# A change to a kernel

A Trainium2 kernel in raw Bass. Each change is traced through the code before it is run; then its result is given, and at the end why.

## The inputs

From the reference program:

~~~python
D_MODEL = 2048
BATCH = 1
SEQ = 256
DEPTH = 2
N_EVEN = (DEPTH + 1) // 2
N_ODD = DEPTH // 2
EPS = 1e-6
ROPE_THETA = 10000.0
Q_BLOCK = 128
A_HEADS = 8
A_HALF_DIM = 64
A_V_DIM = 2 * A_HALF_DIM
A_WIDTH = A_HEADS * A_V_DIM
B_HEADS = 8
B_HEAD_DIM = 128
B_WIDTH = B_HEADS * B_HEAD_DIM
AB_IN = 3 * A_WIDTH + 3 * B_WIDTH
AB_OUT = A_WIDTH + B_WIDTH
C_Q_HEADS = 32
C_KV_HEADS = 4
C_HEAD_DIM = 64
WINDOW = 128
C_KV_WIDTH = C_KV_HEADS * C_HEAD_DIM
C_OUT = C_Q_HEADS * C_HEAD_DIM
C_IN = C_OUT + 2 * C_KV_WIDTH
D_FF = 4 * D_MODEL
kernel_name = 'hybrid_diffattn_stickbreak_swa_sink_trunk'
_drawn_inputs = setup_inputs
def setup_inputs(seed: int = 0) -> dict:
    key = jax.random.key(seed)
    ks = jax.random.split(key, 16)
    f32 = jnp.float32
    def nrm(k, shape, scale):
        return jax.random.normal(k, shape, f32) * scale
    return {
        'x': nrm(ks[0], (BATCH, SEQ, D_MODEL), 1.0),
        'positions': jnp.tile(jnp.arange(SEQ, dtype=jnp.int32)[None, :], (BATCH, 1)),
        'norm_mix': 1.0 + nrm(ks[1], (DEPTH, D_MODEL), 0.02),
        'norm_mlp': 1.0 + nrm(ks[2], (DEPTH, D_MODEL), 0.02),
        'norm_final': 1.0 + nrm(ks[3], (D_MODEL,), 0.02),
        'w_in_ab': nrm(ks[4], (N_EVEN, D_MODEL, AB_IN), D_MODEL ** -0.5),
        'w_out_ab': nrm(ks[5], (N_EVEN, AB_OUT, D_MODEL), AB_OUT ** -0.5),
        'lambda_q1': nrm(ks[6], (N_EVEN, A_HALF_DIM), 0.1),
        'lambda_k1': nrm(ks[7], (N_EVEN, A_HALF_DIM), 0.1),
        'lambda_q2': nrm(ks[8], (N_EVEN, A_HALF_DIM), 0.1),
        'lambda_k2': nrm(ks[9], (N_EVEN, A_HALF_DIM), 0.1),
        'diff_subln': 1.0 + nrm(ks[10], (N_EVEN, A_V_DIM), 0.02),
        'w_in_c': nrm(ks[11], (N_ODD, D_MODEL, C_IN), D_MODEL ** -0.5),
        'w_out_c': nrm(ks[12], (N_ODD, C_OUT, D_MODEL), C_OUT ** -0.5),
        'sinks': nrm(ks[13], (N_ODD, C_Q_HEADS), 1.0),
        'w_up': nrm(ks[14], (DEPTH, D_MODEL, D_FF), D_MODEL ** -0.5),
        'w_down': nrm(ks[15], (DEPTH, D_FF, D_MODEL), D_FF ** -0.5),
    }
def setup_inputs(seed=0):
    import zlib
    import numpy as np
    out = dict(_drawn_inputs(seed))
    spreads = {}
    factors = {'norm_final': 2.947,
     'lambda_q1': 4.097,
     'lambda_k2': 8.0,
     'diff_subln': 4.701,
     'sinks': 3.525}
    for name, (base, spread) in spreads.items():
        noise = np.random.default_rng([zlib.crc32(name.encode()), seed]).standard_normal(out[name].shape)
        drawn = base * np.exp(spread * noise) if base else spread * noise
        out[name] = __import__('jax').numpy.asarray(drawn.astype(out[name].dtype))
    for name, factor in factors.items():
        out[name] = (out[name] * factor).astype(out[name].dtype)
    return out
~~~

## The kernel

This version passes the check below. Parts that the changes do not touch are left out, as marked.

~~~python
from contextlib import ExitStack
import numpy as np
import concourse.bass as bass
from concourse import mybir
F32 = mybir.dt.float32
F32R = mybir.dt.float32r
I32 = mybir.dt.int32
ALU = mybir.AluOpType
ACT = mybir.ActivationFunctionType
AX_X = mybir.AxisListType.X
P = 128
D = 2048
S = 256
TB = S // P
KT = D // P
STEPS = 8
SK = KT // STEPS
LOADS = 4
LK = KT // LOADS
RING = 4
W = 512
WA = 384
NC = D // W
D_FF = 4 * D
SUPER = D_FF // D
HEADS_A, HEADS_B = 8, 8
HEADS = HEADS_A + HEADS_B
GROUPS, PAIRS = 4, 4
DH = 64
EPS = 1e-6
NEG = -1e30
LAM_INIT = 0.8 - 0.6
SCALE_A = DH ** -0.5
# ... lines 34 to 37 left out
U_C = U_MLP0 + 2 * NC * SUPER
U_OC = U_C + 1 + GROUPS
U_MLP1 = U_OC + NC
U_END = U_MLP1 + 2 * NC * SUPER
# ... lines 42 to 46 left out
T_C = T_X2 + NC
T_X3 = T_C + GROUPS
# ... lines 49 to 54 stand in the diff
        def sb(name, shape, dt=F32):
            return ctx.enter_context(nc.sbuf_tensor(name, shape, dt))
        def sem(name):
            return ctx.enter_context(nc.semaphore(name))
        x_sb = sb("x_sb", [P, TB, D])
        X_hi, X_lo = sb("X_hi", [P, KT, S], F32R), sb("X_lo", [P, KT, S], F32R)
        Y_hi, Y_lo = sb("Y_hi", [P, KT, S], F32R), sb("Y_lo", [P, KT, S], F32R)
        raw = sb("raw", [P, LOADS, LK * W])
        w_hi = sb("w_hi", [P, RING, SK * W], F32R)
        w_lo = sb("w_lo", [P, RING, SK * W], F32R)
        ident = sb("ident", [P, P])
        band = sb("band", [P, 3 * P])
        full = sb("full", [P, 3 * P])
        strict = sb("strict", [P, 3 * P])
        strict01 = sb("strict01", [P, P])
        neg_tri = sb("neg_tri", [P, P])
        neg_one = sb("neg_one", [P, P])
        norm_g = sb("norm_g", [P, 4, KT])
        lam_in = sb("lam_in", [P, 4, DH])
        lam = sb("lam", [P, 8])
        subln_s = sb("subln_s", [P, 2])
        sink_in = sb("sink_in", [P, 2 * GROUPS * PAIRS])
        sink8 = sb("sink8", [P, GROUPS * PAIRS, 4])
        half_pow = sb("half_pow", [P, 2])
        pos_i = sb("pos_i", [P, TB], I32)
        pos_f = sb("pos_f", [P, TB])
        inv_freq = sb("inv_freq", [P, DH // 2])
        ang = sb("ang", [P, TB, DH // 2])
        turns_i = sb("turns_i", [P, TB, DH // 2], I32)
        turns_f = sb("turns_f", [P, TB, DH // 2])
        cos = sb("cos", [P, TB, DH // 2])
        sin = sb("sin", [P, TB, DH // 2])
        nsin = sb("nsin", [P, TB, DH // 2])
        ss = sb("ss", [P, 5, TB, NC])
        ms = sb("ms", [P, 5, TB])
        rstd = sb("rstd", [P, 5, TB])
        junk = sb("junk", [P, TB, W])
        junk2 = sb("junk2", [P, TB, P])
        proj = sb("proj", [P, 2, TB * W])
        rot = sb("rot", [P, TB * W])
        rot2 = sb("rot2", [P, TB * W])
# ... lines 96 to 104 left out
        krot = sb("krot", [P, TB, GROUPS * DH])
# ... lines 106 to 112 stand in the diff
        d_c = [small[:, 28 + 4 * i:32 + 4 * i] for i in range(2)]
# ... lines 114 to 118 left out
        def qkv(par):
            return proj[:, par, 0:TB * WA].rearrange("p (t c) -> p t c", t=TB)
# ... lines 121 to 127 stand in the diff
        w_landed = [sem(f"w_landed{j}") for j in range(LOADS)]
        hi_ready, lo_ready = sem("hi_ready"), sem("lo_ready")
        steps_done = sem("steps_done")
        proj_ready = sem("proj_ready")
        x_added = sem("x_added")
        relu_ready = sem("relu_ready")
        hid_ready = sem("hid_ready")
        turned = sem("turned")
        turn_hi, turn_lo = sem("turn_hi"), sem("turn_lo")
        squared = sem("squared")
        stat_v, stat_ready = sem("stat_v"), sem("stat_ready")
        rope_cos = sem("rope_cos")
        rope_sin = sem("rope_sin")
        rope_ready = sem("rope_ready")
        v_ready, k_ready = sem("v_ready"), sem("k_ready")
        qkT_done, qkT_ready = sem("qkT_done"), sem("qkT_ready")
# ... lines 144 to 148 left out
        pv_done, o_ready = sem("pv_done"), sem("o_ready")
        oss_ready, ors_ready, on_ready = sem("oss_ready"), sem("ors_ready"), sem("on_ready")
        oT_done, y_hi, y_lo = sem("oT_done"), sem("y_hi"), sem("y_lo")
        soft_part, soft_done = sem("soft_part"), sem("soft_done")
        sp_part, sp_ready, zm_ready = sem("sp_part"), sem("sp_ready"), sem("zm_ready")
        w_done, wm_ready, wexp_done = sem("w_done"), sem("wm_ready"), sem("wexp_done")
        c_scores, c_max, c_m, c_d = sem("c_scores"), sem("c_max"), sem("c_m"), sem("c_d")
# ... lines 156 to 162 stand in the diff
            def load(src, first, U, wd, wait):
                for j in range(LOADS):
# ... lines 165 to 181 stand in the diff
                load(w_oab, 4 * i, U_OAB + i, W, True)
            with sp_.Fori(0, 2 * NC * SUPER) as i:
                load(w_mlp, 4 * i, U_MLP0 + i, W, True)
            with sp_.Fori(0, 1 + GROUPS) as i:
# ... lines 186 to 199 stand in the diff
                tiles = k if tiles is None else tiles
                pe.wait_ge(lo_ready, 8 * U + k + 1)
# ... lines 202 to 403 left out
            def hooks_ab(k, par, diff, old, stick, first_stick):
# ... lines 405 to 412 left out
                if diff is not None and k == 3:
                    diff_scores(diff, first=isinstance(diff, int) and diff == 0)
                if stick is not None and k == 4:
# ... lines 416 to 422 stand in the diff
            unit_ab(0, 0, first=True)
# ... lines 424 to 434 left out
            for n in range(NC):
                U, par = U_OAB + n, n % 2
                for k in range(STEPS):
                    step(U, k, par, Ys, W, (y_lo, 2 * k + 2) if n == 0 else None,
                         (proj_ready, U - 1) if n < 2 else (x_added, n - 1))
                    if n == 0:
# ... lines 441 to 452 stand in the diff
                        if n == NC:
                            inputs = (turn_lo, 2 * (T_h + NC * s) + k + 1)
                        if n in (0, 1):
                            free = (x_added, a - 1 + n)
                        elif n < NC + 2:
                            free = (relu_ready, r + n - 1)
                        else:
                            free = (x_added, a + n - NC - 1)
                        step(U, k, par, Xs if up else Ys, W, inputs, free)
                        if n == 0 and first and k == 2:
                            turn(T_in + NC - 1, x_added, a, x_sb[:, :, (NC - 1) * W:NC * W])
                        if 1 <= n <= NC and k == 3:
                            turn(T_h + NC * s + n - 1, hid_ready, r + n, wide((n - 1) % 2))
# ... lines 466 to 476 stand in the diff
                    step(U, k, 0, Xs, W, (turn_lo, 2 * T_X2 + k + 1) if first else None, free)
# ... lines 478 to 502 left out
        def _(act):
# ... lines 504 to 525 left out
            def squares(i, c, ready, value):
                act.wait_ge(ready, value)
                if i or c:
                    act.wait_ge(squared, NC * i + c)
                for t in range(TB):
                    last = act.activation(junk[:, t, :], x_sb[:, t, c * W:(c + 1) * W], ACT.Square,
                                          accum_out=ss[:, i, t, c:c + 1])
                last.then_inc(squared, 1)
            def evacuate(U, par, dst, wd, func, i, done):
                act.wait_ge(steps_done, 8 * U + 8)
                for t in range(TB):
# ... lines 537 to 554 stand in the diff
                    if not isinstance(old, int) or old > 0:
                        act.wait_ge(on_ready, old)
                    act.activation(o_sb[:, :], ps[7][:, 0:S], ACT.Copy).then_inc(o_ready, 1)
                if diff is not None and k == 2:
                    act.wait_ge(qkT_done, diff + 1)
# ... lines 560 to 575 left out
                if stick is not None and k == 2:
# ... lines 577 to 584 left out
                    act.activation(sp_a, sp_a, ACT.Exp, scale=-1.0).then_inc(soft_part, 1)
                    act.wait_ge(soft_part, 2 * j + 2)
                    act.activation(sp_a, sp_a, ACT.Ln, bias=1.0).then_inc(soft_done, 1)
                if stick is not None and k == 4:
                    act.wait_ge(wm_ready, stick - HEADS_A + 1)
                    act.wait_ge(pv_done, stick)
                    act.activation(wT, wm, ACT.Exp).then_inc(wexp_done, 1)
# ... lines 592 to 598 stand in the diff
                    act.wait_ge(pT_done, diff + 1)
# ... lines 600 to 619 stand in the diff
            unit_ab(3, 1, diff=2, old=1)
            with act.Fori(2, HEADS_A // 2) as i:
# ... lines 622 to 630 left out
            for n in range(NC):
                U = U_OAB + n
# ... lines 633 to 640 left out
            def mlp(s, U0, T_in, T_h, adds, relus, norm, first, last, very_last):
                a, r = adds + NC * s, relus + NC * s
# ... lines 643 to 648 stand in the diff
                            squares(norm, NC - 1, x_added, a)
                        if n == 0 and first and k == 3:
                            turn_high(T_in + NC - 1, 4 * (NC - 1), X_hi, norm)
                        if 1 <= n <= NC and k == 4:
                            turn_high(T_h + NC * s + n - 1, 4 * (n - 1), Y_hi)
                        if n > NC and (last or very_last) and k == 1:
# ... lines 655 to 665 stand in the diff
                    mlp(s, U0, T_in, T_h, adds, relus, norm, False, False, False)
# ... lines 667 to 683 left out
            def win_slot(k, g, old):
# ... lines 685 to 688 left out
                if k == 2:
                    act.wait_ge(qkT_done, HEADS + 1 + g)
                    act.activation(kT[:, :], ps[6][:, 0:S], ACT.Copy)
                    for b in range(2):
                        last_ = act.activation(qkT[:, b * 2 * S:(b + 1) * 2 * S], ps[(3, 7)[b]][:, :], ACT.Copy)
                    last_.then_inc(qkT_ready, 1)
                if k >= 5:
                    evac_pT(g, k - 5)
                if k >= 4:
# ... lines 698 to 703 stand in the diff
                    if first and k == 3:
# ... lines 705 to 715 stand in the diff
            with act.Fori(1, GROUPS - 1) as g:
                unit_c(U_C + 2 + g, wide(0), (g, g - 1))
            g = GROUPS - 1
            for n in range(NC):
                U = U_OC + n
                for k in range(STEPS):
# ... lines 722 to 728 left out
                    if n >= 2:
                        for c in ((0, 1) if n == 2 else (2,)):
                            if k == (0, 2, 2)[c]:
# ... lines 732 to 738 stand in the diff
                if k >= STEPS:
                    U, k = U + 1, k - STEPS
                dve.wait_ge(hi_ready, 8 * U + k + 1)
                dve.tensor_tensor(w_lo[:, k % RING, 0:SK * wd],
                                  raw[:, k // 2, (k % 2) * SK * wd:(k % 2 + 1) * SK * wd],
                                  w_hi[:, k % RING, 0:SK * wd].bitcast(F32), ALU.subtract).then_inc(lo_ready, 1)
            def turn_low(n, kt0, A, g=None):
                A_hi, A_lo = A
                for b in range(2):
                    dve.wait_ge(turn_hi, 2 * n + b + 1)
                    if g is None:
                        at = some(kt0 + 2 * b, 2)
                        last = dve.tensor_tensor(A_lo[:, at, :], ps[4 + b][:, :].rearrange("p (a b) -> p a b", a=2),
                                                 A_hi[:, at, :].bitcast(F32), ALU.subtract)
                    else:
                        for q in range(2):
                            kt = kt0 + 2 * b + q
                            last = dve.scalar_tensor_tensor(out=A_lo[:, kt, :], in0=ps[4 + b][:, q * S:(q + 1) * S],
# ... lines 757 to 760 left out
            def add(U, par, n, before, steps=STEPS):
                dve.wait_ge(steps_done, 8 * U + steps)
                if not isinstance(before, int) or before >= NC:
                    dve.wait_ge(x_added, before - NC + 1)
                for t in range(TB):
                    xc = x_sb[:, t, n * W:(n + 1) * W]
                    last = dve.tensor_tensor(xc, ps[2 * par + t][:, :], xc, ALU.add)
                last.then_inc(x_added, 1)
            def stat(i):
                dve.wait_ge(squared, NC * (i + 1))
# ... lines 771 to 821 stand in the diff
                                  cos[:, :, None, :].to_broadcast([P, TB, 2 * groups, DH // 2]),
                                  ALU.mult).then_inc(rope_cos, 1)
            def rope_sum(n, dst, tmp):
                dve.wait_ge(rope_cos, n + 1)
                dve.wait_ge(rope_sin, 2 * n + 2)
                dve.tensor_tensor(dst, dst, tmp, ALU.add).then_inc(rope_ready, 1)
# ... lines 828 to 836 left out
            def slot_ab(k, par, diff=None, old=None, stick=None, first_stick=False):
# ... lines 838 to 864 left out
                if stick is not None and k == 4:
                    dve.wait_ge(w_done, stick - HEADS_A + 1)
                    if not first_stick:
                        dve.wait_ge(wexp_done, stick - HEADS_A)
# ... lines 869 to 875 stand in the diff
                            c = 2 * m + q
                            last = dve.tensor_tensor_reduce(out=sc[:, 0, m, r], in0=ps[5 + m][:, r], in1=full[:, r],
                                                            scale=1.0, scalar=-3.0e38, op0=ALU.add, op1=ALU.max,
                                                            accum_out=mx[:, c:c + 1])
# ... lines 880 to 890 left out
                if diff is not None and k == 5:
# ... lines 892 to 903 left out
                    dve.scalar_tensor_tensor(out=p_sb[:, P:3 * P], in0=sc[:, 0, 1, P:3 * P], scalar=rs[:, 3:4],
                                             in1=p_sb[:, P:3 * P], op0=ALU.mult, op1=ALU.add).then_inc(p_ready, 1)
                if old is not None and k == 4:
                    dve.wait_ge(y_hi, old + 1)
# ... lines 908 to 927 stand in the diff
            unit_ab(2, 0, diff=1, old=0)
# ... lines 929 to 935 left out
                unit_ab(u, None, stick=u - 1)
# ... lines 937 to 948 stand in the diff
                         low=(T_X1 + n - 1, 4 * (n - 1), Xs, 1) if n > 0 else None)
            def mlp(s, U0, T_in, T_h, adds, norm, first, last, very_last):
                a = adds + NC * s
# ... lines 952 to 959 stand in the diff
                            turn_low(T_in + NC - 1, 4 * (NC - 1), Xs, norm)
                        if 1 <= n <= NC and k == 4:
# ... lines 962 to 969 stand in the diff
                    mlp(s, U0, T_in, T_h, adds, norm, False, False, False)
# ... lines 971 to 1063 left out
            added = NC + NC * SUPER
            g = GROUPS - 1
# ... lines 1066 to 1071 stand in the diff
                        if k == 6:
                            evac_pT(g, 1)
# ... lines 1074 to 1087 left out
                            add(U, 0, 0, added, 6)
                    if n >= 2:
# ... lines 1090 to 1115 stand in the diff
            for b in (0, 2):
                cols = slice(b * P, (b + 1) * P)
                keep(band[:, cols], ALU.is_ge, NEG, 1, -1)
                keep(full[:, cols], ALU.is_ge, NEG, 1, -1)
# ... lines 1120 to 1127 stand in the diff
            def rope(n, src, tmp, groups):
# ... lines 1129 to 1178 left out
            def shift(g, j):
                n = PAIRS * g + j
                pool.wait_ge(c_m, n + 1)
                for q, r in ((0, slice(0, P)), (1, slice(P, 3 * P))):
                    v = sc[:, j % 2, :, r]
                    m = M_c[j % 2].rearrange("p (e q) -> p e q", q=2)[:, :, q:q + 1]
                    last = pool.tensor_tensor(v, v, m.to_broadcast([P, 2, r.stop - r.start]), ALU.subtract)
# ... lines 1186 to 1193 left out
            rsqrt(3)
# ... lines 1195 to 1201 stand in the diff
    import concourse.bacc as bacc
# ... lines 1203 to 1209 left out
    w_in_ab, w_in_c, positions = np.asarray(w_in_ab)[0], np.asarray(w_in_c)[0], np.asarray(positions)
# ... lines 1211 to 1215 left out
    mlp = np.concatenate([up, down], axis=2).reshape(-1, D, W)
# ... lines 1217 to 1241 left out
~~~

## The check

Each version is built for the chip and then run in the instruction-level simulator with its race detector on. The run must end, and the outputs must be finite and agree with the reference within bounds. A version can fail by a data race, a semaphore race, a deadlock, NaN or inf, wrong values, a read of memory that it has not written, or a refusal by the build. The simulator fills memory that was never written with NaN and refuses most reads of bytes that still belong to an earlier tile.

## Change 1, to the kernel above

~~~diff
--- before.py
+++ after.py
@@ -49,6 +49,8 @@
 T_H1 = T_X3 + NC
 def some(start, size):
     return slice(start, start + size) if isinstance(start, int) else bass.ds(start, size)
+def stick_pv_at(head):
+    return 5 if isinstance(head, int) and head == HEADS - 1 else 6
 def trunk_kernel(nc, x, positions, norm_t, norm_final, w_ab, w_oab, w_mlp, w_c, w_oc,
                  lambdas, subln, sinks, out):
     with ExitStack() as ctx:
@@ -106,7 +108,7 @@
         k_cur = sb("k_cur", [P, TB, 2, DH])
         v_cur = sb("v_cur", [P, TB, DH + 1])
         ps = [ctx.enter_context(nc.psum_tensor(f"bank{i}", [P, W], F32)) for i in range(8)]
-        final_g = raw[:, 0, :]
+        final_g = [rot[:, :], rot2[:, :]]
         mx, negm, sums, rs = (small[:, 4 * i:4 * i + 4] for i in range(4))
         oss, ors = small[:, 16:18], small[:, 18:20]
         M_c = [small[:, 20 + 4 * i:24 + 4 * i] for i in range(2)]
@@ -121,7 +123,9 @@
         def wide(par):
             return proj[:, par, :].rearrange("p (t c) -> p t c", t=TB)
         consts = sem("consts")
+        pos_landed = sem("pos_landed")
         smalls = sem("smalls")
+        g_landed = sem("g_landed")
         x_landed = [sem(f"x_landed{c}") for c in range(NC)]
         made_part, made = sem("made_part"), sem("made")
         trig_v, trig_a, trig = sem("trig_v"), sem("trig_a"), sem("trig")
@@ -156,7 +160,9 @@
         c_sub, c_exp = sem("c_sub"), sem("c_exp")
         c_pT, c_pT_a, c_pT_v = sem("c_pT"), sem("c_pT_a"), sem("c_pT_v")
         c_pv, c_den, c_on = sem("c_pv"), sem("c_den"), sem("c_on")
-        fin, stored = sem("fin"), sem("stored")
+        times_done = sem("times_done")
+        block_done = sem("block_done")
+        fin_a, fin_v, stored = sem("fin_a"), sem("fin_v"), sem("stored")
         block = ctx.enter_context(nc.Block())
         @block.sync
         def _(sp_):
@@ -165,17 +171,16 @@
                     if wait:
                         sp_.wait_ge(lo_ready, 8 * U - 6 + 2 * j)
                     sp_.dma_start(raw[:, j, 0:LK * wd], src[first + j]).then_inc(w_landed[j], 16)
+            sp_.dma_start(pos_i[:, :], positions).then_inc(pos_landed, 16)
             sp_.dma_start(norm_g[:, :, :], norm_t).then_inc(consts, 16)
             for c in range(NC):
                 sp_.dma_start(x_sb[:, :, c * W:(c + 1) * W],
                               x.rearrange("(t p) d -> p t d", p=P)[:, :, c * W:(c + 1) * W]).then_inc(x_landed[c], 16)
-                if c > 0:
-                    sp_.dma_start(raw[:, c - 1, 0:LK * WA], w_ab[c - 1]).then_inc(w_landed[c - 1], 16)
-            sp_.dma_start(raw[:, NC - 1, 0:LK * WA], w_ab[NC - 1]).then_inc(w_landed[NC - 1], 16)
-            sp_.dma_start(pos_i[:, :], positions).then_inc(smalls, 16)
-            sp_.dma_start(lam_in[:, :, :].rearrange("p a b -> p (a b)"), lambdas).then_inc(smalls, 16)
-            sp_.dma_start(subln_s[:, 0:1], subln).then_inc(smalls, 16)
-            sp_.dma_start(sink_in[:, :], sinks).then_inc(smalls, 16)
+                sp_.dma_start(raw[:, c, 0:LK * WA], w_ab[c]).then_inc(w_landed[c], 16)
+                if c == NC - 2:
+                    sp_.dma_start(lam_in[:, :, :].rearrange("p a b -> p (a b)"), lambdas).then_inc(smalls, 16)
+                    sp_.dma_start(subln_s[:, 0:1], subln).then_inc(smalls, 16)
+                    sp_.dma_start(sink_in[:, :], sinks).then_inc(smalls, 16)
             with sp_.Fori(1, HEADS) as i:
                 load(w_ab, 4 * i, i, WA, True)
             with sp_.Fori(0, NC) as i:
@@ -186,14 +191,17 @@
                 load(w_c, 4 * i, U_C + i, W, True)
             with sp_.Fori(0, NC) as i:
                 load(w_oc, 4 * i, U_OC + i, W, True)
+            sp_.wait_ge(qkT_done, HEADS + GROUPS)
+            for h in range(2):
+                sp_.dma_start(final_g[h], norm_final[:, h * D // 2:(h + 1) * D // 2]).then_inc(g_landed, 16)
             with sp_.Fori(0, 2 * NC * SUPER) as i:
                 load(w_mlp, 4 * (2 * NC * SUPER) + 4 * i, U_MLP1 + i, W, True)
-            sp_.wait_ge(lo_ready, 8 * U_END - 6)
-            sp_.dma_start(final_g, norm_final).then_inc(w_landed[0], 16)
-            for c in range(TB):
-                sp_.wait_ge(fin, c + 1)
-                sp_.dma_start(out.rearrange("(t p) d -> p t d", p=P)[:, c, :], x_sb[:, c, :]).then_inc(stored, 16)
-            sp_.wait_ge(stored, 16 * TB)
+            for t in range(TB):
+                for ready, h in ((fin_a, 0), (fin_v, 1)):
+                    cols = slice(h * D // 2, (h + 1) * D // 2)
+                    sp_.wait_ge(ready, t + 1)
+                    sp_.dma_start(out[t * P:(t + 1) * P, cols], x_sb[:, t, cols]).then_inc(stored, 16)
+            sp_.wait_ge(stored, 16 * 2 * TB)
         @block.tensor
         def _(pe):
             def step(U, k, par, A, wd, inputs=None, free=None, tiles=None):
@@ -416,7 +424,7 @@
                     stick_sum(stick, first_stick)
                 if old is not None and k == 4:
                     diff_oT(old)
-                if stick is not None and k == 6:
+                if stick is not None and k == stick_pv_at(stick):
                     stick_pv(stick, 1 - par, first_stick)
                 if diff is not None and k == 7:
                     diff_pT(diff, first=isinstance(diff, int) and diff == 0)
@@ -441,12 +449,31 @@
                         hooks_ab(k, par, None, None, HEADS - 1, False)
                     elif k == 2:
                         turn(T_X1 + n - 1, x_added, n, x_sb[:, :, (n - 1) * W:n * W])
-            def mlp(s, U0, T_in, T_h, adds, relus, first, last):
+            def last_steps(U):
+                for t in range(TB):
+                    for k in range(STEPS - RING, STEPS):
+                        if t == 0:
+                            pe.wait_ge(lo_ready, 8 * U + k + 1)
+                        for q in range(SK):
+                            kt = SK * k + q
+                            rh = w_hi[:, k % RING, q * W:(q + 1) * W]
+                            rl = w_lo[:, k % RING, q * W:(q + 1) * W]
+                            cols = slice(t * P, (t + 1) * P)
+                            pe.matmul(ps[2 + t][:, :], Y_lo[:, kt, cols], rh, start=False, stop=False)
+                            pe.matmul(ps[2 + t][:, :], Y_hi[:, kt, cols], rl, start=False, stop=False)
+                            prod = pe.matmul(ps[2 + t][:, :], Y_hi[:, kt, cols], rh,
+                                             start=False, stop=(kt == KT - 1))
+                        if t == TB - 1:
+                            prod.then_inc(steps_done, 1)
+                    if t == 0:
+                        prod.then_inc(block_done, 1)
+            def mlp(s, U0, T_in, T_h, adds, relus, first, last, very_last=False):
                 a, r = adds + NC * s, relus + NC * s
                 for n in range(2 * NC):
                     U, par = U0 + 2 * NC * s + n, n % 2
                     up = n < NC
-                    for k in range(STEPS):
+                    final = very_last and n == 2 * NC - 1
+                    for k in range(STEPS - RING if final else STEPS):
                         inputs = None
                         if n == 0 and first:
                             inputs = (turn_lo, 2 * T_in + k + 1)
@@ -466,11 +493,13 @@
                         if n > NC and last and k == 2:
                             turn(T_h + NC * SUPER + n - NC - 1, x_added, a + n - NC,
                                  x_sb[:, :, (n - NC - 1) * W:(n - NC) * W])
+                    if final:
+                        last_steps(U)
             def mlps(U0, T_in, T_h, adds, relus, turns_after):
                 mlp(0, U0, T_in, T_h, adds, relus, True, False)
                 with pe.Fori(1, SUPER - 1) as s:
                     mlp(s, U0, T_in, T_h, adds, relus, False, False)
-                mlp(SUPER - 1, U0, T_in, T_h, adds, relus, False, turns_after)
+                mlp(SUPER - 1, U0, T_in, T_h, adds, relus, False, turns_after, not turns_after)
             mlps(U_MLP0, T_X1, T_H0, NC, 0, True)
             def unit_c(U, hooks, free, first=False):
                 for k in range(STEPS):
@@ -537,18 +566,15 @@
                     last = act.activation(dst[:, t, 0:wd], ps[2 * par + t][:, 0:wd], func,
                                           scale=rstd[:, i, t:t + 1])
                 last.then_inc(done, 1)
+            act.preload_act_table_set("trig_and_small")
+            act.wait_ge(trig_v, 9)
+            act.activation(cos[:, :, :], ang[:, :, :], ACT.Sin, scale=0.5)
+            act.activation(sin[:, :, :], ang[:, :, :], ACT.Sin)
+            act.activation(nsin[:, :, :], ang[:, :, :], ACT.Sin, scale=-1.0).then_inc(trig_a, 1)
             act.wait_ge(consts, 16)
             turn_high(T_X0, 0, X_hi, 0)
             for k in range(RING):
                 split(0, k, WA)
-            def angles():
-                act.wait_ge(trig_v, 9)
-                act.activation(cos[:, :, :], ang[:, :, :], ACT.Sin, scale=0.5)
-                act.activation(sin[:, :, :], ang[:, :, :], ACT.Sin)
-                act.activation(nsin[:, :, :], ang[:, :, :], ACT.Sin, scale=-1.0).then_inc(trig_a, 1)
-                act.preload_act_table_set("natural_log_exp_and_others")
-                act.wait_ge(trig_v, 12)
-                act.activation(lam[:, 2:4], lam[:, 0:2], ACT.Exp).then_inc(trig_a, 1)
             def slot_ab(k, diff=None, old=None, stick=None, first_stick=False):
                 if old is not None and k == 0:
                     act.wait_ge(pv_done, old + 1)
@@ -592,7 +618,7 @@
                 if old is not None and k == 4:
                     act.wait_ge(oT_done, old + 1)
                     act.activation(Y_hi[:, old, :], ps[4][:, 0:S], ACT.Copy, scale=subln_s[:, 1:2]).then_inc(y_hi, 1)
-                if stick is not None and k == 6:
+                if stick is not None and k == stick_pv_at(stick):
                     act.wait_ge(pv_done, stick + 1)
                     act.activation(Y_hi[:, stick, :], ps[7][:, 0:S], ACT.Copy).then_inc(y_hi, 1)
                 if diff is not None and k == 7:
@@ -600,20 +626,23 @@
                     act.activation(pT[:, 0, :], ps[7][:, 0:3 * P], ACT.Copy).then_inc(pT_ready, 1)
             def unit_ab(U, par, wd_next=WA, **heads):
                 for k in range(STEPS):
+                    if k == STEPS - 1:
+                        if isinstance(U, int) and U == 0:
+                            act.wait_ge(stat_ready, 1)
+                        if not isinstance(U, int) or U >= 2:
+                            act.wait_ge(pv_done, U - 1)
+                        evacuate(U, par, qkv(par), WA, ACT.Copy, 0, proj_ready)
                     split(U, k + RING, WA if k + RING < STEPS else wd_next)
                     if isinstance(U, int) and U == 0:
                         if k in (0, 2, 4):
                             turn_high(T_X0 + k // 2 + 1, 4 * (k // 2 + 1), X_hi, 0)
-                        if k == 1:
-                            angles()
-                        if k >= 4:
-                            squares(0, k - 4, x_landed[k - 4], 16)
+                        if 3 <= k <= 6:
+                            squares(0, k - 3, x_landed[k - 3], 16)
+                        if k == 5:
+                            act.preload_act_table_set("natural_log_exp_and_others")
+                            act.wait_ge(trig_v, 12)
+                            act.activation(lam[:, 2:4], lam[:, 0:2], ACT.Exp).then_inc(trig_a, 1)
                     slot_ab(k, **heads)
-                if isinstance(U, int) and U == 0:
-                    act.wait_ge(stat_ready, 1)
-                if not isinstance(U, int) or U >= 2:
-                    act.wait_ge(pv_done, U - 1)
-                evacuate(U, par, qkv(par), WA, ACT.Copy, 0, proj_ready)
             unit_ab(0, 0)
             unit_ab(1, 1, diff=0)
             unit_ab(2, 0, diff=1, old=0)
@@ -643,6 +672,11 @@
                 for n in range(2 * NC):
                     U, par = U0 + 2 * NC * s + n, n % 2
                     for k in range(STEPS):
+                        if k == STEPS - 1 and n < NC:
+                            if n == 0 and first:
+                                act.wait_ge(stat_ready, norm + 1)
+                            act.wait_ge(turned, 2 * (T_h + NC * s + n - 1))
+                            evacuate(U, par, wide(n % 2), W, ACT.Relu, norm, relu_ready)
                         if not (very_last and n == 2 * NC - 1 and k + RING >= STEPS):
                             split(U, k + RING, W)
                         if n == 0 and first and k == 1:
@@ -655,11 +689,6 @@
                             squares(norm + 1, n - NC - 1, x_added, a + n - NC)
                         if n > NC and last and k == 3:
                             turn_high(T_h + NC * SUPER + n - NC - 1, 4 * (n - NC - 1), X_hi, norm + 1)
-                    if n < NC:
-                        if n == 0 and first:
-                            act.wait_ge(stat_ready, norm + 1)
-                        act.wait_ge(turned, 2 * (T_h + NC * s + n - 1))
-                        evacuate(U, par, wide(n % 2), W, ACT.Relu, norm, relu_ready)
             def mlps(U0, T_in, T_h, adds, relus, norm, final):
                 mlp(0, U0, T_in, T_h, adds, relus, norm, True, False, False)
                 with act.Fori(1, SUPER - 1) as s:
@@ -698,6 +727,12 @@
                     exps(g, k - 4)
             def unit_c(U, dst, hooks, first=False):
                 for k in range(STEPS):
+                    if k == STEPS - 1:
+                        if first:
+                            act.wait_ge(stat_ready, 3)
+                        else:
+                            act.wait_ge(rope_ready, U - U_C + HEADS_A)
+                        evacuate(U, 0, dst, W, ACT.Copy, 2, proj_ready)
                     split(U, k + RING, W)
                     if first and k == 1:
                         squares(2, NC - 1, x_added, NC + NC * SUPER)
@@ -705,11 +740,6 @@
                         turn_high(T_X2 + NC - 1, 4 * (NC - 1), X_hi, 2)
                     if hooks is not None:
                         win_slot(k, *hooks)
-                if first:
-                    act.wait_ge(stat_ready, 3)
-                else:
-                    act.wait_ge(rope_ready, U - U_C + HEADS_A)
-                evacuate(U, 0, dst, W, ACT.Copy, 2, proj_ready)
             unit_c(U_C, kv[:, :, :], None, first=True)
             unit_c(U_C + 1, wide(0), None)
             unit_c(U_C + 2, wide(0), (0, None))
@@ -732,7 +762,15 @@
                                 squares(3, c, x_added, NC + NC * SUPER + c + 1)
                                 turn_high(T_X3 + c, 4 * c, X_hi, 3)
             mlps(U_MLP1, T_X3, T_H1, 2 * NC + NC * SUPER, NC * SUPER, 3, True)
-            squares(4, NC - 1, x_added, 2 * NC + 2 * NC * SUPER)
+            for t in range(TB):
+                act.wait_ge(x_added, 2 * (NC + NC * SUPER) + t)
+                act.wait_ge(squared, NC * 5 - 1 + t)
+                act.activation(junk[:, t, :], x_sb[:, t, (NC - 1) * W:D], ACT.Square,
+                               accum_out=ss[:, 4, t, NC - 1:NC]).then_inc(squared, 1)
+                act.wait_ge(stat_ready, 5 + t)
+                act.wait_ge(times_done, 2)
+                act.activation(x_sb[:, t, 0:D // 2], x_sb[:, t, 0:D // 2], ACT.Copy,
+                               scale=rstd[:, 4, t:t + 1]).then_inc(fin_a, 1)
         @block.vector
         def _(dve):
             def split(U, k, wd):
@@ -771,51 +809,57 @@
                 dve.tensor_reduce(ms[:, i, :], ss[:, i, :, :], AX_X, ALU.add).then_inc(stat_v, 1)
                 dve.wait_ge(stat_v, 2 * i + 1)
                 dve.tensor_scalar(ms[:, i, :], ms[:, i, :], 1.0 / D, EPS, ALU.mult, ALU.add).then_inc(stat_v, 1)
+            dve.wait_ge(made, 2)
+            dve.wait_ge(pos_landed, 16)
+            dve.tensor_copy(pos_f[:, :], pos_i[:, :]).then_inc(trig_v, 1)
+            dve.wait_ge(trig_v, 1)
+            for t in range(TB):
+                dve.tensor_scalar(ang[:, t, :], inv_freq[:, :], pos_f[:, t:t + 1], None, ALU.mult).then_inc(trig_v, 1)
+            dve.wait_ge(trig_v, 3)
+            flat = "p t c -> p (t c)"
+            a2, i2, f2 = (v[:, :, :].rearrange(flat) for v in (ang, turns_i, turns_f))
+            dve.tensor_scalar(i2, a2, 1.0 / (2.0 * np.pi), None, ALU.mult).then_inc(trig_v, 1)
+            dve.wait_ge(trig_v, 4)
+            dve.tensor_copy(f2, i2).then_inc(trig_v, 1)
+            parts = [6.28125]
+            parts.append(float(np.float32(np.round((2 * np.pi - parts[0]) * 2 ** 21) / 2 ** 21)))
+            parts.append(float(np.float32(2 * np.pi - parts[0] - parts[1])))
+            for j, part in enumerate(parts):
+                dve.wait_ge(trig_v, 5 + j)
+                dve.scalar_tensor_tensor(out=a2, in0=f2, scalar=-part, in1=a2,
+                                         op0=ALU.mult, op1=ALU.add).then_inc(trig_v, 1)
+            dve.wait_ge(trig_v, 8)
+            lim = 3.1415925
+            dve.tensor_scalar(a2, a2, -lim, lim, ALU.max, ALU.min).then_inc(trig_v, 1)
             dve.wait_ge(consts, 16)
             turn_low(T_X0, 0, (X_hi, X_lo), 0)
             for k in range(RING):
                 split(0, k, WA)
-            def angles():
-                dve.wait_ge(made, 1)
-                dve.wait_ge(smalls, 64)
-                dve.tensor_copy(pos_f[:, :], pos_i[:, :]).then_inc(trig_v, 1)
-                dve.wait_ge(trig_v, 1)
-                for t in range(TB):
-                    dve.tensor_scalar(ang[:, t, :], inv_freq[:, :], pos_f[:, t:t + 1], None, ALU.mult).then_inc(trig_v, 1)
-                dve.wait_ge(trig_v, 3)
-                flat = "p t c -> p (t c)"
-                a2, i2, f2 = (v[:, :, :].rearrange(flat) for v in (ang, turns_i, turns_f))
-                dve.tensor_scalar(i2, a2, 1.0 / (2.0 * np.pi), None, ALU.mult).then_inc(trig_v, 1)
-                dve.wait_ge(trig_v, 4)
-                dve.tensor_copy(f2, i2).then_inc(trig_v, 1)
-                parts = [6.28125]
-                parts.append(float(np.float32(np.round((2 * np.pi - parts[0]) * 2 ** 21) / 2 ** 21)))
-                parts.append(float(np.float32(2 * np.pi - parts[0] - parts[1])))
-                for j, part in enumerate(parts):
-                    dve.wait_ge(trig_v, 5 + j)
-                    dve.scalar_tensor_tensor(out=a2, in0=f2, scalar=-part, in1=a2,
-                                             op0=ALU.mult, op1=ALU.add).then_inc(trig_v, 1)
-                dve.wait_ge(trig_v, 8)
-                lim = 3.1415925
-                dve.tensor_scalar(a2, a2, -lim, lim, ALU.max, ALU.min).then_inc(trig_v, 1)
-                for j in range(2):
-                    dve.tensor_tensor_reduce(out=junk2[:, j, 0:DH], in0=lam_in[:, 2 * j, :], in1=lam_in[:, 2 * j + 1, :],
-                                             scale=1.0, scalar=0.0, op0=ALU.mult, op1=ALU.add,
-                                             accum_out=lam[:, j:j + 1]).then_inc(trig_v, 1)
-                dve.tensor_scalar(subln_s[:, 1:2], subln_s[:, 0:1], 1.0 - LAM_INIT, None, ALU.mult).then_inc(trig_v, 1)
-                for q in range(2):
-                    dve.tensor_scalar(sink8[:, :, :].rearrange("p n (e q) -> p (n e) q", q=2)[:, :, q], sink_in[:, :],
-                                      1.0 / SCALE_A, None, ALU.mult).then_inc(trig_v, 1)
-                dve.wait_ge(trig_a, 1)
-                c2 = cos[:, :, :].rearrange(flat)
-                dve.tensor_tensor(c2, c2, c2, ALU.mult).then_inc(trig_v, 1)
-                dve.wait_ge(trig_v, 15)
-                dve.tensor_scalar(c2, c2, -2.0, 1.0, ALU.mult, ALU.add).then_inc(trig, 1)
-                dve.wait_ge(trig_a, 2)
-                dve.tensor_tensor(lam[:, 4:5], lam[:, 3:4], lam[:, 2:3], ALU.subtract).then_inc(trig_v, 1)
-                dve.wait_ge(trig_v, 16)
-                dve.tensor_scalar(lam[:, 5:6], lam[:, 4:5], LAM_INIT, None, ALU.subtract).then_inc(trig_v, 1)
-                dve.wait_ge(trig_v, 17)
+            def small_tables(k):
+                if k == 1:
+                    dve.wait_ge(trig_a, 1)
+                    c2 = cos[:, :, :].rearrange(flat)
+                    dve.tensor_tensor(c2, c2, c2, ALU.mult).then_inc(trig_v, 1)
+                    dve.wait_ge(trig_v, 10)
+                    dve.tensor_scalar(c2, c2, -2.0, 1.0, ALU.mult, ALU.add).then_inc(trig, 1)
+                if k == 3:
+                    dve.wait_ge(smalls, 48)
+                    for j in range(2):
+                        dve.tensor_tensor_reduce(out=junk2[:, j, 0:DH], in0=lam_in[:, 2 * j, :],
+                                                 in1=lam_in[:, 2 * j + 1, :], scale=1.0, scalar=0.0,
+                                                 op0=ALU.mult, op1=ALU.add,
+                                                 accum_out=lam[:, j:j + 1]).then_inc(trig_v, 1)
+                    dve.tensor_scalar(subln_s[:, 1:2], subln_s[:, 0:1], 1.0 - LAM_INIT, None,
+                                      ALU.mult).then_inc(trig_v, 1)
+                    for q in range(2):
+                        dve.tensor_scalar(sink8[:, :, :].rearrange("p n (e q) -> p (n e) q", q=2)[:, :, q],
+                                          sink_in[:, :], 1.0 / SCALE_A, None, ALU.mult).then_inc(trig_v, 1)
+                if k == 6:
+                    dve.wait_ge(trig_a, 2)
+                    dve.tensor_tensor(lam[:, 4:5], lam[:, 3:4], lam[:, 2:3], ALU.subtract).then_inc(trig_v, 1)
+                    dve.wait_ge(trig_v, 16)
+                    dve.tensor_scalar(lam[:, 5:6], lam[:, 4:5], LAM_INIT, None, ALU.subtract).then_inc(trig_v, 1)
+                    dve.wait_ge(trig_v, 17)
             def rope_x(n, src, dst, groups):
                 blocks = "p t (g d) -> p t g d"
                 dve.tensor_tensor(dst.rearrange(blocks, d=DH // 2), src.rearrange(blocks, d=DH // 2),
@@ -869,7 +913,7 @@
                     dve.wait_ge(zm_ready, stick - HEADS_A + 1)
                     dve.tensor_tensor(wm, ps[6][:, 0:3 * P], zm, ALU.add).then_inc(wm_ready, 1)
                 if diff is not None and k == 3:
-                    dve.wait_ge(made, 1)
+                    dve.wait_ge(made, 3)
                     dve.wait_ge(scores_done, diff + 1)
                     for m in range(2):
                         for q, r in ((0, slice(0, P)), (1, slice(P, 3 * P))):
@@ -908,20 +952,19 @@
                     dve.scalar_tensor_tensor(out=Y_lo[:, old, :], in0=ps[4][:, 0:S], scalar=subln_s[:, 1:2],
                                              in1=Y_hi[:, old, :].bitcast(F32), op0=ALU.mult,
                                              op1=ALU.subtract).then_inc(y_lo, 1)
-                if stick is not None and k == 6:
+                if stick is not None and k == stick_pv_at(stick):
                     dve.wait_ge(y_hi, stick + 1)
                     dve.tensor_tensor(Y_lo[:, stick, :], ps[7][:, 0:S], Y_hi[:, stick, :].bitcast(F32),
                                       ALU.subtract).then_inc(y_lo, 1)
             def unit_ab(U, par, wd_next=WA, **heads):
                 for k in range(STEPS):
+                    if isinstance(U, int) and U == 0 and k == 7:
+                        stat(0)
                     split(U, k + RING, WA if k + RING < STEPS else wd_next)
                     if isinstance(U, int) and U == 0:
                         if k in (0, 2, 4):
                             turn_low(T_X0 + k // 2 + 1, 4 * (k // 2 + 1), (X_hi, X_lo), 0)
-                        if k == 1:
-                            angles()
-                        if k == 7:
-                            stat(0)
+                        small_tables(k)
                     slot_ab(k, par, **heads)
             unit_ab(0, 0)
             unit_ab(1, 1, diff=0)
@@ -937,12 +980,13 @@
             unit_ab(HEADS - 1, None, wd_next=W, stick=HEADS - 2)
             def unit_out(U, par, n, before, heads=None, low=None, low_k=3):
                 for k in range(STEPS):
+                    if k == STEPS - 1:
+                        add(U, par, n, before)
                     split(U, k + RING, W)
                     if heads is not None:
                         slot_ab(k, None, **heads)
                     if low is not None and k == low_k:
                         turn_low(*low)
-                add(U, par, n, before)
             Xs, Ys = (X_hi, X_lo), (Y_hi, Y_lo)
             for n in range(NC):
                 unit_out(U_OAB + n, n % 2, n, n, heads=dict(stick=HEADS - 1) if n == 0 else None,
@@ -952,8 +996,12 @@
                 for n in range(2 * NC):
                     U, par = U0 + 2 * NC * s + n, n % 2
                     for k in range(STEPS):
+                        if k == STEPS - 1 and n >= NC and not (very_last and n == 2 * NC - 1):
+                            add(U, par, n - NC, a + n - NC)
                         if not (very_last and n == 2 * NC - 1 and k + RING >= STEPS):
                             split(U, k + RING, W)
+                        if very_last and n > NC and k == 3:
+                            times_g(n - NC - 1)
                         if n == 0 and first and k == 2:
                             stat(norm)
                         if n == 0 and first and k == 3:
@@ -962,8 +1010,13 @@
                             turn_low(T_h + NC * s + n - 1, 4 * (n - 1), Ys)
                         if n > NC and last and k == 3:
                             turn_low(T_h + NC * SUPER + n - NC - 1, 4 * (n - NC - 1), Xs, norm + 1)
-                    if n >= NC:
-                        add(U, par, n - NC, a + n - NC)
+            def times_g(c):
+                dve.wait_ge(g_landed, 32)
+                dve.wait_ge(squared, NC * 4 + c + 1)
+                for t in range(TB):
+                    xc = x_sb[:, t, c * W:(c + 1) * W]
+                    last_ = dve.tensor_tensor(xc, xc, final_g[c // 2][:, c % 2 * W:(c % 2 + 1) * W], ALU.mult)
+                last_.then_inc(times_done, 1)
             def mlps(U0, T_in, T_h, adds, norm, final):
                 mlp(0, U0, T_in, T_h, adds, norm, True, False, False)
                 with dve.Fori(1, SUPER - 1) as s:
@@ -1066,6 +1119,8 @@
             for n in range(NC):
                 U = U_OC + n
                 for k in range(STEPS):
+                    if n >= 1 and k == STEPS - 1:
+                        add(U, n % 2, n, added + n)
                     split(U, k + RING, W)
                     if n == 0:
                         win_slot(k, g, g - 1)
@@ -1090,26 +1145,41 @@
                         for c in ((0, 1) if n == 2 else (2,)):
                             if k == (0, 2, 2)[c]:
                                 turn_low(T_X3 + c, 4 * c, Xs, 3)
-                if n >= 1:
-                    add(U, n % 2, n, added + n)
             mlps(U_MLP1, T_X3, T_H1, added + NC, 3, True)
-            stat(4)
-            dve.wait_ge(stat_ready, 5)
-            dve.wait_ge(w_landed[0], 16 * U_END + 16)
+            last_c = slice((NC - 1) * W, D)
             for t in range(TB):
-                dve.scalar_tensor_tensor(out=x_sb[:, t, :], in0=x_sb[:, t, :], scalar=rstd[:, 4, t:t + 1],
-                                         in1=final_g, op0=ALU.mult, op1=ALU.mult).then_inc(fin, 1)
+                dve.wait_ge((block_done, steps_done)[t], (1, 8 * (U_END + 1))[t])
+                if t == 0:
+                    dve.wait_ge(x_added, 2 * (NC + NC * SUPER) - NC)
+                xc = x_sb[:, t, last_c]
+                dve.tensor_tensor(xc, ps[2 + t][:, :], xc, ALU.add).then_inc(x_added, 1)
+                dve.wait_ge(squared, NC * 5 + t)
+                dve.tensor_reduce(ms[:, 4, t:t + 1], ss[:, 4, t, :], AX_X, ALU.add).then_inc(stat_v, 1)
+                dve.wait_ge(stat_v, 9 + 2 * t)
+                dve.tensor_scalar(ms[:, 4, t:t + 1], ms[:, 4, t:t + 1], 1.0 / D, EPS, ALU.mult, ALU.add).then_inc(stat_v, 1)
+                dve.wait_ge(stat_ready, 5 + t)
+                if t == 0:
+                    dve.wait_ge(times_done, NC - 1)
+                xc2 = x_sb[:, t, D // 2:last_c.start]
+                dve.tensor_scalar(xc2, xc2, rstd[:, 4, t:t + 1], None, ALU.mult)
+                dve.scalar_tensor_tensor(out=xc, in0=xc, scalar=rstd[:, 4, t:t + 1],
+                                         in1=final_g[1][:, W:2 * W], op0=ALU.mult, op1=ALU.mult).then_inc(fin_v, 1)
         @block.gpsimd
         def _(pool):
-            zeros = [ident, band, full, strict]
-            fills = [(t, 0.0) for t in zeros] + [(strict01, 1.0), (neg_tri, -1.0), (neg_one, -1.0), (half_pow, -0.5)]
+            pool.memset(ident[:, :], 0.0).then_inc(made_part, 1)
+            pool.wait_ge(made_part, 1)
+            pool.affine_select(out=ident[:, :], in_=ident[:, :], compare_op=ALU.not_equal, fill=1.0, base=0,
+                               pattern=[[-1, P]], channel_multiplier=1).then_inc(made, 1)
+            for f in range(DH // 2):
+                freq = np.float32(10000.0) ** np.float32(-2.0 * f / DH)
+                last = pool.memset(inv_freq[:, f:f + 1], float(freq))
+            last.then_inc(made, 1)
+            fills = [(t, 0.0) for t in (band, full, strict)]
+            fills += [(strict01, 1.0), (neg_tri, -1.0), (neg_one, -1.0), (half_pow, -0.5)]
             for t, v in fills:
                 pool.memset(t[:, :], v).then_inc(made_part, 1)
             pool.memset(v_cur[:, :, :], 1.0).then_inc(made_part, 1)
-            for f in range(DH // 2):
-                freq = np.float32(10000.0) ** np.float32(-2.0 * f / DH)
-                pool.memset(inv_freq[:, f:f + 1], float(freq)).then_inc(made_part, 1)
-            pool.wait_ge(made_part, len(fills) + 1 + DH // 2)
+            pool.wait_ge(made_part, len(fills) + 2)
             def keep(view, op, fill, down, along):
                 return pool.affine_select(out=view, in_=view, compare_op=op, fill=fill, base=0,
                                           pattern=[[along, P]], channel_multiplier=down)
@@ -1120,8 +1190,7 @@
                 keep(strict[:, cols], ALU.is_gt, NEG, -1, 1)
             keep(band[:, P:2 * P], ALU.is_gt, NEG, -1, 1)
             keep(strict01[:, :], ALU.is_gt, 0.0, -1, 1)
-            keep(neg_tri[:, :], ALU.is_ge, 0.0, 1, -1)
-            keep(ident[:, :], ALU.not_equal, 1.0, 1, -1).then_inc(made, 1)
+            keep(neg_tri[:, :], ALU.is_ge, 0.0, 1, -1).then_inc(made, 1)
             def rsqrt(i):
                 pool.wait_ge(stat_v, 2 * i + 2)
                 pool.tensor_tensor(rstd[:, i, :], ms[:, i, :], half_pow[:, :], ALU.pow).then_inc(stat_ready, 1)
@@ -1195,7 +1264,10 @@
             with pool.Fori(NC * SUPER // 2, NC * SUPER) as i:
                 square(2 * i, 0)
                 square(2 * i + 1, 1)
-            rsqrt(4)
+            for t in range(TB):
+                pool.wait_ge(stat_v, 10 + 2 * t)
+                pool.tensor_tensor(rstd[:, 4, t:t + 1], ms[:, 4, t:t + 1], half_pow[:, t:t + 1],
+                                   ALU.pow).then_inc(stat_ready, 1)
 def kernel(x, positions, norm_mix, norm_mlp, norm_final, w_in_ab, w_out_ab,
            lambda_q1, lambda_k1, lambda_q2, lambda_k2, diff_subln,
            w_in_c, w_out_c, sinks, w_up, w_down):
~~~

### Trace

1. Hunks in order.
 - `stick_pv_at` helper: slot 5 for head 15 when the head is an int, else 6.
 - `final_g` moves from `raw[:, 0, :]` to `[rot, rot2]`.
 - New semaphores `pos_landed`, `g_landed`, `times_done`, `block_done`, `fin_a`, `fin_v`; `fin` is removed.
 - Sync: load order changes, `smalls` totals 48, gains load after `qkT_done`, four output stores.
 - PE: `last_steps` takes the last four steps of the final unit, banks 2 and 3, block t=0 then t=1.
 - ACT: sine work goes first; `evacuate` goes ahead of the k=7 split; per-block tail.
 - DVE: angle work first, `small_tables`, `add` ahead of the k=7 split, `times_g`, per-block tail.
 - Pool: constants reordered, `made` counts to 3, per-block rsqrt.

2. Startup counts. Pool: `ident` fill gives `made_part` 1 and its select gives `made` 1; `inv_freq` gives `made` 2. Then seven fills and `v_cur` bring `made_part` to 9, and `len(fills) + 2` is 9. The last `keep` gives `made` 3, which the k=3 mask use now awaits. Who writes `pos_i` before DVE reads it? The first DMA, closed by `dve.wait_ge(pos_landed, 16)`.

3. `trig_v` by hand. Copy 1, two products 3, turns 4, copy back 5, three parts 8, clamp 9; ACT waits 9. At k=1 the cosine square gives 10, and the wait is 10. At k=3 two reductions give 11 and 12, subln 13, sinks 15. ACT's wait for 12 before the Exp therefore covers both reductions. At k=6 the difference gives 16, then 17. The `smalls` wait of 48 matches three DMAs.

4. Does unit 0 lock up? ACT makes `squares` at k=3 to 6 and Exp at k=5; DVE needs `trig_a` 2 at k=6. ACT's k=7 evacuation needs `stat_ready` 1, from DVE's `stat(0)`, which now stands ahead of DVE's k=7 split and so does not need ACT's k=7 `hi_ready`. No cycle here.

5. Evacuation ahead of the k=7 split, later units. It needs `steps_done` 8U+8. PE's step 7 of U needs `lo_ready` 8U+8, produced by the splits at k=3, already issued on both engines. `pv_done` U-1 for a diff head is already awaited at k=0 by `act.wait_ge(pv_done, old + 1)`; for a stick head, U-2 was done in unit U-1. In unit_c the wait is on `rope_ready`; the DVE side is left out. For the groups, `qkT_done` is awaited at ACT k=2, which suggests that the rope comes earlier; the K rope's slot cannot be seen.

6. DVE `add` ahead of the k=7 split waits for the same PE step 7, also fed by k=3. `x_added` for the next unit's k=1 squares and k=2 turns is only earlier. The slot of `add(U, 0, 0, added, 6)` is in left-out lines, so its order against the moved n=1 add is not decided here.

7. Head 15's PV at slot 5. PE sum at k=4, DVE `wm_ready` at k=4, ACT `wexp_done` at k=4, PE PV at k=5. Printed PE and DVE callers pass the int `HEADS - 1`. PE step 7 needs `y_lo` 16, now produced a slot earlier.

8. Gains. `rot` and `rot2` are 1024 floats each, half of D. Are they still read when the DMA lands? `sp_.wait_ge(qkT_done, HEADS + GROUPS)` is 20, the value that ACT awaits for group 3 (`HEADS + 1 + g`), the last transpose. Uses in left-out lines cannot be excluded. `g_landed` 32 covers both DMAs.

9. `times_g(c)` runs at n=5, 6, 7 for c=0, 1, 2, k=3. It waits `squared` 17+c, which ACT makes at k=1 of that unit. Column c's last add was at k=7 of unit NC+c. `times_done` reaches 3, so the waits for 2 and for NC-1 can be met.

10. PE's final unit. par is 1, so `ps[2 + t]` are the right banks. Steps 4 to 7 occupy ring slots 0 to 3, and no split follows them, so rereading them for t=1 is sound. `block_done` gets 1 after t=0. `steps_done` gets one per k while t=1: four, after four from the ordinary steps. The final unit adds eight, as every unit does.

11. Tail counts for t=0. The 39 earlier adds (4+16+4+15) meet the wait for 36; the new add makes 40, which ACT awaits. `squared` 19 then 20; `stat_v` 9 and 10; `stat_ready` 5. All can be met, and `fin_a` and `fin_v` reach 1.

12. Tail for t=1: `dve.wait_ge((block_done, steps_done)[t], (1, 8 * (U_END + 1))[t])`. What is the highest `steps_done`? The numbering gives `U_END = U_MLP1 + 2 * NC * SUPER`, that is U_MLP1+32. The final unit is U0 + 8·3 + 7 = U_MLP1+31 = U_END-1. Its completion value by the convention of `evacuate` and `add` is 8U+8 = 8·U_END. The wait asks for 8·U_END+8, one whole unit more.

13. Could extra increments somewhere fill the eight? The MLP1 units' `evacuate` and `add` wait exactly 8U+8; eight surplus counts earlier would let those waits pass a unit early and read unfinished banks, which the passing version does not do. The removed code agrees on U_END: `w_landed[0]` at `16 * U_END + 16` was one load beyond U_END weight loads, so units run 0 to U_END-1. In `last_steps`, only `if t == TB - 1: prod.then_inc(steps_done, 1)` increments, four times. Nothing follows on PE. The wait cannot be met.

14. Consequence: DVE stops before the second block's add. ACT's t=1 wait for `x_added` 41 stays at 40, Pool waits for `stat_v` 12, and Sync waits for `fin_a` 2. Every party depends on DVE.

15. Weighing. The over-large count is certain on every schedule. The unseen slots in steps 5, 6 and 8 are only possibilities, and no printed line shows a fault met before it. The run is expected to stop in the last block with DVE waiting for ever on `steps_done`.

Verdict before the run: it deadlocks (chance of passing: 4 in 100).

### Result

The version deadlocked.

~~~text
DeadlockException: Deadlock detected!
simulate(): machine quiescent with 11 timeline(s) still parked — deadlock:
  The program has branches, so an instruction said to be still to come may never run.
  Core 0: DVE is stuck at I-15113 (TensorTensor, kernel.py:1155): steps_done (Sem119) is 744 and must be >= 752. Everything found on this core that adds to it has run; PE I-9417 (Matmult, kernel.py:464) is the last in program order.
  Core 0: SP is stuck at I-367 (DMACopy, kernel.py:203): fin_a (Sem176) is 1 and must be >= 2. ACT I-12354 (Activation, kernel.py:772) would add 1, but comes 3 instructions after I-12350, where ACT is stuck.
  Core 0: ACT is stuck at I-12350 (EventSemaphore, just before kernel.py:768): x_added (Sem121) is 40 and must be >= 41. DVE I-15113 (TensorTensor, kernel.py:1155) would add 1, but DVE is stuck at it.
  Core 0: PE is stuck at I-15366 (EventSemaphore, just after kernel.py:464): barrier_Pool_Activation_PE_DVE_SP_release (Sem97) is 0 and must be >= 1. PL I-15373 (EventSemaph
~~~

## Trying a fix

Steps 12 and 13 found this fault: DVE's line gives `steps_done` 744, which is 8 * `U_END`, while the t=1 wait asks for 752, which is 8 * (`U_END` + 1). The stops of ACT at `x_added` 40 and SP at `fin_a` 1 follow from it.

~~~diff
--- before.py
+++ after.py
@@ -1149,5 +1149,5 @@
             last_c = slice((NC - 1) * W, D)
             for t in range(TB):
-                dve.wait_ge((block_done, steps_done)[t], (1, 8 * (U_END + 1))[t])
+                dve.wait_ge((block_done, steps_done)[t], (1, 8 * U_END)[t])
                 if t == 0:
                     dve.wait_ge(x_added, 2 * (NC + NC * SUPER) - NC)
~~~

The final unit is `U_END` - 1, so its last product raises `steps_done` to 8 * `U_END`, exactly the new bound, and bank 3 is complete by then. The t=1 chain can continue: `x_added` 41, `squared` 21, `stat_v` 12, `stat_ready` 6, then `fin_a` and `fin_v` 2. The run already reached this point without a reported race, so what remains is a race or a wrong value in the second block's tail. Chance of passing: 91 in 100.

The patched version passed the check.

The pass confirms the lowered bound and that the second block's tail runs to its end, with no second fault behind the first. The try was wrong to confine a possible wrong value to the second block's tail: the deadlocked run never reached the comparison of outputs, so a wrong value from any hunk was still possible, and only this pass speaks against one. The patched version was not run on a chip. The patch cures the fault: DVE still waits for the final unit's last matmul before reading bank 3. It gives up nothing of the change, neither the block-wise tail nor its overlap.

## Why change 1 failed

The rule comes from the code: after unit U has run, `steps_done` stands at 8U+8, as `dve.wait_ge(steps_done, 8 * U + steps)` in `add` shows with `steps` at 8. Before the change the last column's add took its bound from that line, with the unit's own number U, so it could not ask for a unit beyond the last.

A chip would hang too: the Trainium skill's page "Debugging Trainium Hangs" names an unsatisfiable semaphore wait as a cause.

The trace in hindsight. The forecast before the run of the change was right. Steps 12 and 13 decided it, and the message bears out both figures; the stops of ACT and Sync in step 14 are confirmed as well. Steps 5, 6 and 8 rested partly on left-out lines (the K rope's slot, the order of the n=0 add, later uses of `rot` and `rot2`). The patched version keeps all three places and passes, which settles them for the simulator only.

To carry over. When a tail loop gets its own wait on a running count, compute the count after the last unit, numbered U_END-1, by the same 8U+8 formula as the other waits, and check that the threshold does not exceed it and still covers the last matmul whose result is read.
